# A change to a kernel

A Trainium2 kernel in raw Bass. Each change is traced through the code before it is run; then its result is given, and at the end why.

## The inputs

From the reference program:

~~~python
D_MODEL = 2048
BATCH = 1
SEQ = 256
DEPTH = 2
MLSTM_HEADS = 4
MLSTM_V_DIM = D_MODEL // (2 * MLSTM_HEADS)
MLSTM_QK_DIM = MLSTM_V_DIM // 2
MLSTM_CHUNK = 64
CONV_WIDTH = 4
HEAD_DIM = 64
ATTN_HEADS = D_MODEL // (2 * HEAD_DIM)
KV_HEADS = 4
WINDOW = 128
ATTN_BLOCK = WINDOW
D_FF = 4 * D_MODEL
NORM_EPS = 1e-6
N_MOD = 6
MLSTM_QK_W = MLSTM_HEADS * MLSTM_QK_DIM
MLSTM_V_W = MLSTM_HEADS * MLSTM_V_DIM
ATTN_Q_W = ATTN_HEADS * HEAD_DIM
ATTN_KV_W = KV_HEADS * HEAD_DIM
D_MIX = MLSTM_V_W + ATTN_Q_W
IN_SIZES = (MLSTM_QK_W, MLSTM_QK_W, MLSTM_V_W, MLSTM_V_W, MLSTM_HEADS, MLSTM_HEADS, ATTN_Q_W, ATTN_KV_W, ATTN_KV_W)
D_IN = sum(IN_SIZES)
N_A_LAYERS = DEPTH // 2
N_B_LAYERS = DEPTH - N_A_LAYERS
S5_WIDTH = D_MODEL
S5_GROUP = 16
S5_GROUPS = S5_WIDTH // S5_GROUP
S5_STATE = 64
DT_MIN = 1e-3
DT_MAX = 1e-1
FOX_HEAD_DIM = 128
FOX_HEADS = D_MODEL // FOX_HEAD_DIM
FOX_WIDTH = FOX_HEADS * FOX_HEAD_DIM
Q_BLOCK = 128
RMS_EPS = 1e-6
NEG_INF = -1e30
def setup_inputs(seed=0):
    out = dict(first_inputs(seed))
    for name, value in second_inputs(seed + 1).items():
        if name != "x":
            out[name + "_2"] = value
    return out
def setup_inputs(seed=0):
    import zlib
    import numpy as np
    out = dict(_drawn_inputs(seed))
    spreads = {}
    factors = {'conv_b': 8.0,
     'b_i': 8.0,
     'g_mlstm_head': 3.274,
     'norm_post_2': 3.005,
     's5_a_re_2': 8.0,
     's5_b_glu_2': 8.0,
     'kv_norm_2': 4.75}
    for name, (base, spread) in spreads.items():
        noise = np.random.default_rng([zlib.crc32(name.encode()), seed]).standard_normal(out[name].shape)
        drawn = base * np.exp(spread * noise) if base else spread * noise
        out[name] = jnp.asarray(drawn.astype(out[name].dtype))
    for name, factor in factors.items():
        out[name] = (out[name] * factor).astype(out[name].dtype)
    return out
~~~

## The kernel

This version passes the check below. Parts that the changes do not touch are left out, as marked.

~~~python
import numpy as np
from contextlib import ExitStack
import concourse.bass as bass
from concourse import mybir
F32 = mybir.dt.float32
F32R = mybir.dt.float32r
ALU = mybir.AluOpType
ACT = mybir.ActivationFunctionType
AX = mybir.AxisListType
P = 128
T = 256
KT = 16
D = 2048
BIG = -1e30
RING = 5
EPS = 1e-6
PRE_MIX, POST_MIX, PRE_MLP, POST_MLP, B_ADA, CONV_W, CONV_B, G_HEAD, G_ATT, SINK, GATE_B = (
    0, 16, 32, 48, 64, 160, 192, 200, 208, 216, 232)
PER_LAYER = 234
S5_PRE, S5_POST, S5_D, S5_BGLU, KV_G, FOX_PRE, FOX_POST, C_COL, KV_BF = (
    2 * PER_LAYER + n for n in (0, 16, 32, 48, 64, 80, 96, 112, 128))
N_PRM = 2 * PER_LAYER + 129
IDENT, NDIST, MASKT, MASKF, N_CST = 0, 128, 512, 640, 1024
SLABS = ([("ka", 0), ("ka", 1), ("va", 0), ("va", 1), ("gate", 0)]
# ... lines 25 to 27 left out
class Lane:
    def __init__(self, sem):
        self.sem, self.n, self.items, self.seen = sem, 0, [], {}
    def need(self, waits):
        out = []
        for w in waits:
            if w is None:
                continue
            if isinstance(w, list):
                out += self.need(w)
            elif self.seen.get(id(w[0]), 0) < w[1]:
                self.seen[id(w[0])] = w[1]
                out.append(w)
        return out
    def put(self, fn, *waits, sig=True):
        w = self.need(waits)
        if sig:
            self.n += 1
        self.items.append((w, fn, self.sem if sig else None, 1))
        return (self.sem, self.n)
    def dma(self, fn, sem, value, *waits):
        self.items.append((self.need(waits), fn, sem, 16))
        return (sem, value)
    def last(self):
        return (self.sem, self.n) if self.n else None
    def emit(self, eng):
        for waits, fn, sem, by in self.items:
            for s, v in waits:
                eng.wait_ge(s, v)
            ins = fn(eng)
            if sem is not None:
                ins.then_inc(sem, by)
class Slots:
    def __init__(self, items):
        self.items, self.free, self.order = items, [[] for _ in items], list(range(len(items)))
    def ready(self, n=1):
        return len(self.order) >= n
    def take(self):
        i = self.order.pop(0)
        return i, self.items[i], self.free[i]
    def give(self, i, *tokens):
        self.free[i] = list(tokens)
        self.order.append(i)
def build(nc, d, out):
    ctx = ExitStack()
    with ctx:
# ... lines 74 to 76 left out
        def at(name, shape, off, dt=F32):
            return nc.alloc_sbuf_tensor_at(name, (P, *shape), dt, offset=off)
        def psum(name):
            return ctx.enter_context(nc.psum_tensor(name, [P, 512], F32))
        def sem(name):
            return ctx.enter_context(nc.semaphore(name))
        o = base
        X = at("X", (KT, T), o); o += 16 * kb
        RAW = [at(f"raw{i}", (KT, 128), o + 8 * kb * i) for i in range(RING)]; o += 8 * kb * RING
        WH = [at(f"wh{i}", (KT, 128), o + 8 * kb * i, F32R) for i in range(2)]; o += 16 * kb
        WL = [at(f"wl{i}", (KT, 128), o + 8 * kb * i, F32R) for i in range(2)]; o += 16 * kb
        CST = at("cst", (N_CST,), o); o += 4 * N_CST
        PRM = at("prm", (N_PRM,), o); o += (4 * N_PRM + 63) // 64 * 64
        MOD = at("mod", (12, 16), o); o += 768
        ONES = at("ones", (256,), o); o += 1024
        SM = at("sm", (96,), o); o += 384
        RS = at("rs", (T,), o); o += 1024
        LN = at("ln", (T,), o); o += 1024
        A0 = o
        HH = at("HH", (KT, T), A0, F32R)
        HL = at("HL", (KT, T), A0 + 16 * kb, F32R)
        M = A0 + 32 * kb
        assert M + 92 * kb <= top, (M + 92 * kb, top)
        def m(name, shape, off, dt=F32):
            return at(name, shape, int(M + off * kb), dt)
        BK = [psum(f"bk{i}") for i in range(8)]
# ... lines 103 to 109 left out
        gbank = Slots([0, 1, 2])
        bbank = Slots([3, 4, 5, 6, 7])
        def mm(out_, l, r, start, stop, *waits, sig=False):
            return pe.put(lambda e: e.matmul(out_, l, r, start=start, stop=stop, skip_group_check=True),
                          *waits, sig=sig)
        def tr(out_, in_, *waits, sig=False):
            n = in_.shape[0]
            return pe.put(lambda e: e.transpose(out_, in_, ident[0:n, 0:n]), *waits, sig=sig)
        def fn(out_, in_, f, *waits, **kw):
            return act.put(lambda e: e.activation(out_, in_, f, **kw), *waits)
        def tt(out_, a, b, op, *waits):
            return dve.put(lambda e: e.tensor_tensor(out_, a, b, op), *waits)
        def ts(out_, a, s1, s2, op0, op1, *waits):
            if op1 is None:
                return dve.put(lambda e: e.tensor_scalar(out_, a, s1, None, op0), *waits)
            return dve.put(lambda e: e.tensor_scalar(out_, a, s1, s2, op0, op1), *waits)
        def stt(out_, a, s, b, op0, op1, *waits):
            return dve.put(lambda e: e.scalar_tensor_tensor(out_, a, s, b, op0, op1), *waits)
        def cp(out_, in_, *waits):
            return dve.put(lambda e: e.tensor_copy(out_, in_), *waits)
        def rec(out_, in_, *waits):
            return dve.put(lambda e: e.reciprocal(out_, in_), *waits)
        def bc(ap, n):
            return ap.rearrange("p (a t) -> p a t", a=1).to_broadcast([ap.shape[0], n, ap.shape[1]])
        def fence():
            return [t for t in (pe.last(), act.last(), dve.last()) if t]
        stream = []
        def ada(l, piece):
            return [("ada", d["w_ada"][l, piece, k], (l, piece, k)) for k in range(16)]
        def slabs(w, idx):
            return [("w", w[i], None) for i in idx]
        def blend(a, b):
            out_, n = [], 0
            for i, s in enumerate(a):
                out_.append(s)
                while n < len(b) and (n + 1) * len(a) <= (i + 1) * len(b):
                    out_.append(b[n])
                    n += 1
            return out_ + b[n:]
        SHIFT_A, SCALE_A, GATE_A, SHIFT_M, SCALE_M, GATE_M = range(6)
        stream += ada(0, SCALE_A) + ada(0, SHIFT_A)
        mlp_order = [n for j in range(4) for n in [("u", 16 * j + i) for i in range(16)]
                     + [("d", 16 * j + i) for i in range(16)]]
        for l in range(2):
            stream += blend(slabs(d["w_in"][l], range(37)), ada(l, GATE_A) * (l == 0) + ada(l, SCALE_M))
            stream += blend(slabs(d["w_out"][l], range(16)), ada(l, SHIFT_M))
            up_down = [("w", d["w_up" if k == "u" else "w_down"][l, i], None) for k, i in mlp_order]
            stream += blend(up_down, ada(l, GATE_M) + (ada(1, SCALE_A) + ada(1, SHIFT_A) + ada(1, GATE_A) if l == 0 else []))
        stream += slabs(d["s5_w_in"], range(32))
        stream += slabs(d["s5_w_glu"], range(16))
        stream += slabs(d["s5_w_out"], range(16))
        stream += slabs(d["kv_w"], range(33))
        stream += slabs(d["fox_w_in"], range(32))
        stream += slabs(d["fox_w_out"], range(16))
        raw_free = [[] for _ in range(RING)]
        loaded, staged_at = [0], [0]
        wslots = Slots([0, 1])
        ready = []
        tasks = {"scan": [], "tr": [], "ada": [], "att": [], "mix": []}
        WIDTH = {"scan": 4, "tr": 4, "ada": 1, "att": 2, "mix": 1}
        later = set()
        def load_next():
            n = loaded[0]
            if n >= len(stream):
                return
            loaded[0] += 1
            s = n % RING
            dst = RAW[s][:, :, :].rearrange("p a b -> p (a b)")
            sp.dma(lambda e, dst=dst, src=stream[n][1]: e.dma_start(dst, src), s_raw[s],
                   16 * (n // RING + 1), raw_free[s])
        ACC = m("acc", (D,), 80)
        ROW = m("row", (2, 512), 88)
        acc_tok, acc_read, acc_gen = [None], [True], [None]
        row_n = [0, 0]
        row_free = [None, None]
        mod_ready = {}
        def grab(n=1):
            while not bbank.ready(n):
                yield
            return [bbank.take() for _ in range(n)]
        def finish_ada(l, piece, tok):
            toks = []
            yield True
            for c in range(4):
                (i, b, free), = yield from grab()
                r_ = c % 2
                t = mm(BK[b][0:1, :], ONES[:, 0:1], ACC[:, 512 * c:512 * c + 512], True, True,
                       tok, free, ones_tok, sig=True)
                acc_tok[0] = t
                acc_read[0] = c == 3
                yield
                last = fn(ROW[0:1, r_, :], BK[b][0:1, :], ACT.Copy, t, row_free[r_])
                bbank.give(i, last)
                row_n[r_] += 1
                dst = MOD[32 * c:32 * c + 32, 6 * l + piece, :]
                src = ROW[0:1, r_, :].rearrange("o (p k) -> o p k", k=16)
                t = act.dma(lambda e, dst=dst, src=src: e.dma_start(dst, src), s_row[r_], 16 * row_n[r_], last)
                row_free[r_] = t
                toks.append(t)
            yield
            yield
            col = MOD[:, 6 * l + piece, :]
            b0 = PER_LAYER * l + B_ADA + 16 * piece
            t = tt(col, col, PRM[:, b0:b0 + 16], ALU.add, toks, prm_tok)
            if piece in (SCALE_A, SCALE_M):
                g = PER_LAYER * l + (PRE_MIX if piece == SCALE_A else PRE_MLP)
                t = stt(col, col, 1.0, PRM[:, g:g + 16], ALU.add, ALU.mult, t)
            if piece in (GATE_A, GATE_M):
                g = PER_LAYER * l + (POST_MIX if piece == GATE_A else POST_MLP)
                t = tt(col, col, PRM[:, g:g + 16], ALU.mult, t)
            mod_ready[(l, piece)] = t
        def stage_next():
            n = staged_at[0]
            if n >= len(stream):
                return
            staged_at[0] += 1
            kind, _, key = stream[n]
            s = n % RING
            here = (s_raw[s], 16 * (n // RING + 1))
            if kind == "ada":
                l, piece, k = key
                raw = RAW[s][:, :, :].rearrange("p a b -> p (a b)")
                if k == 0:
                    while not acc_read[0]:
                        pump()
                    t = ts(ACC[:, :], raw, CA[:, 0:1], None, ALU.mult, None, here, ca_tok, acc_tok[0])
                else:
                    t = stt(ACC[:, :], raw, CA[:, k:k + 1], ACC[:, :], ALU.mult, ALU.add, here, dve.last())
                raw_free[s] = [t]
                if k == 15:
                    acc_read[0] = False
                    acc_gen[0] = finish_ada(l, piece, t)
                    tasks["ada"].append(acc_gen[0])
            else:
                i, w, free = wslots.take()
                th = fn(WH[w][:, :, :], RAW[s][:, :, :], ACT.Copy, here, free)
                tl = tt(WL[w][:, :, :], RAW[s][:, :, :], WH[w][:, :, :].bitcast(F32), ALU.subtract, here, th, free)
                raw_free[s] = [th, tl]
                ready.append((i, w, [th, tl]))
            load_next()
        def pump(n=1):
            for r in range(n):
                for kind in tasks:
                    for g in tasks[kind][:WIDTH[kind]]:
                        if r and g in later:
                            continue
                        later.discard(g)
                        try:
                            if next(g):
                                later.add(g)
                        except StopIteration:
                            tasks[kind].remove(g)
        def idle():
            return not any(tasks.values())
        def drain():
            while not idle():
                pump()
        def bank():
            while not bbank.ready():
                pump()
            return bbank.take()
        def want_mod(key):
            while key not in mod_ready:
                n = staged_at[0]
                if acc_read[0] or stream[n][0] == "ada" and stream[n][2][2]:
                    if stream[n][0] == "ada" or wslots.ready():
                        stage_next()
                if not idle():
                    pump()
            return mod_ready[key]
        def gemm(count, xh, xl, xready, evac, each=2, korder=None):
            order = korder or range(KT)
            pending = None
            for n in range(count):
                while not ready:
                    stage_next()
                i, w, wt = ready.pop(0)
# ... lines 287 to 293 left out
                wslots.give(i, t)
                while not ready and staged_at[0] < len(stream):
                    stage_next()
                if pending:
# ... lines 298 to 303 left out
        cst_tok = sp.dma(lambda e: e.dma_start(CST[:, :], d["cst"]), s_cst, 16)
        prm_tok = sp.dma(lambda e: e.dma_start(PRM[:, :], d["prm"]), s_prm, 16)
        for _ in range(RING):
            load_next()
        x_tok = act.dma(lambda e: e.dma_start(Xf, d["x"]), s_tab, 16)
        ones_tok = dve.put(lambda e: e.memset(ONES[:, :], 1.0))
        pe.need([cst_tok, ones_tok])
        pe.items.append(([cst_tok, ones_tok], lambda e: e.wait_ge(s_cst, 16), None, 0))
        CA, CE = SM[:, 16:32], SM[:, 32:48]
        ccol = PRM[:, C_COL:C_COL + 16]
        t = fn(CE, ccol, ACT.Exp, prm_tok, scale=-1.0)
        t = ts(CE, CE, 1.0, None, ALU.add, None, t)
        t = rec(CE, CE, t)
        ca_tok = tt(CA, CE, ccol, ALU.mult, t, prm_tok)
        SQ = m("sq", (KT, T), 60)
        def stats(*waits):
            i, b, free = bank()
            for k in range(KT):
                t = fn(SQ[:, k, :], X[:, k, :], ACT.Square, *waits)
                t = mm(BK[b][:, 0:T], ONES[:, 0:128], SQ[:, k, :], k == 0, k == KT - 1, t, free, sig=k == KT - 1)
            t = rsqrt(RS[:, :], BK[b][:, 0:T], D, LN[:, :], t)
            bbank.give(i, act.last())
            return t
        def rsqrt(out_, in_, n, tmp, *waits):
            t = fn(tmp, in_, ACT.Ln, *waits, scale=1.0 / n, bias=EPSC[:, :])
            return fn(out_, tmp, ACT.Exp, t, scale=-0.5)
# ... lines 330 to 332 left out
        act.items.append((act.need([eps_tok]), lambda e: e.wait_ge(dve.sem, eps_tok[1]), None, 0))
        def scaled(gs, toks, *waits):
            for k in range(KT):
                yield
                toks.append(stt(SQ[:, k, :], X[:, k, :], gs[:, k:k + 1], RS[:, :], ALU.mult, ALU.mult, *waits))
        def to_h(gs, sh, ts_, *waits, early=None):
            toks, hi = [], {}
            for k in range(KT + 2):
                if k < KT:
                    t = early[k] if early else stt(SQ[:, k, :], X[:, k, :], gs[:, k:k + 1], RS[:, :],
                                                   ALU.mult, ALU.mult, ts_, *waits)
                    if sh is None:
                        hi[k] = fn(HH[:, k, :], SQ[:, k, :], ACT.Copy, t, *waits)
                    else:
                        hi[k] = fn(HH[:, k, :], SQ[:, k, :], ACT.Identity, t, *waits, bias=sh[:, k:k + 1])
                if k >= 2:
                    j = k - 2
                    hf = HH[:, j, :].bitcast(F32)
                    if sh is None:
                        t = tt(HL[:, j, :], SQ[:, j, :], hf, ALU.subtract, hi[j])
                    else:
                        t = stt(HL[:, j, :], SQ[:, j, :], sh[:, j:j + 1], hf, ALU.add, ALU.subtract, hi[j])
                    toks.append([hi[j], t])
            return toks
        class Squares:
            def __init__(self, off, name, *waits):
                self.t = [m(f"{name}{i}", (T,), off + i) for i in range(3)]
                self.n, self.tok, self.waits = 0, None, list(waits)
            def add(self, src, *waits, scale=1.0):
                s = self.t[0] if self.n == 0 else self.t[1 + self.n % 2]
                prev = self.tok[1] if self.n > 2 else None
                t = fn(s[:, :], src, ACT.Square, *waits, prev, self.waits, scale=scale)
                if self.n:
                    u = tt(self.t[0][:, :], self.t[0][:, :], s[:, :], ALU.add, t, self.tok[0])
                    self.tok = [u, self.tok[0]]
                else:
                    self.tok = [t, None]
                self.n += 1
                return t
        def add_y(Y, gg, gtok, sq, *waits, norm=True):
            i, b, free = bank()
            t = mm(BK[b][:, 0:T], ONES[:, 0:128], sq.t[0][:, :], True, True, sq.tok[0], free, sig=True)
            t0 = rsqrt(RS[:, :], BK[b][:, 0:T], D, LN[:, :], t, *waits)
            bbank.give(i, t0)
            i, b, free = bank()
            st, xs = [], []
            for k in range(KT + 1):
# ... lines 380 to 382 left out
                if k:
# ... lines 384 to 386 left out
                    if norm:
                        t = fn(SQ[:, j, :], X[:, j, :], ACT.Square, t)
                        t = mm(BK[b][:, 0:T], ONES[:, 0:128], SQ[:, j, :], j == 0, j == KT - 1, t, free,
                               sig=j == KT - 1)
            if norm:
                t = rsqrt(RS[:, :], BK[b][:, 0:T], D, LN[:, :], t, st[-1])
            bbank.give(i, t)
            return xs, t
        def split(hi, lo, src, *waits):
            th = fn(hi, src, ACT.Copy, *waits)
            tl = tt(lo, src, hi.bitcast(F32), ALU.subtract, th, *waits)
            return [th, tl]
        QA = m("qa", (8, T), 0)
        QAL = m("qal", (8, T), 0, F32R)
        KA = m("ka", (2, T), 8)
        VA = m("va", (2, T), 10)
        QM = m("qm", (4, T), 12)
        KM = m("km", (4, T), 16)
        VM = m("vm", (2, 1024), 20)
        OS = m("os", (8, T), 28)
        OSL = m("osl", (8, T), 28, F32R)
        AHI = m("ahi", (8, T), 36, F32R)
        MHI = m("mhi", (8, T), 44, F32R)
        S0 = 52
        Y1 = m("y1", (KT, T), 12)
        CV = [m(f"cv{i}", (3 + T,), S0 + 1.125 * i) for i in range(2)]
        CO = [m(f"co{i}", (T,), S0 + 2.25 + i) for i in range(2)]
        TV = [m(f"tv{i}", (T,), S0 + 4.25 + i) for i in range(2)]
        EV = [m(f"ev{i}", (T,), S0 + 6.25 + i) for i in range(2)]
        GI = m("gi", (T,), S0 + 8.25)
        GF = m("gf", (T,), S0 + 9.25)
        GT = m("gt", (T,), S0 + 10.25)
        GR = m("gr", (2, T), S0 + 11.25)
        AC = m("ac", (2, 4), S0 + 13.25)
        DN, EM = GF, GT
        E0 = m("e0", (384,), S0 + 13.5)
        HN = m("hn", (2, T), S0 + 15)
        HS = m("hs", (2, T), S0 + 17)
        MF = m("mf", (8, T), 44)
        HG = m("hg", (2, T), 20)
        TA = [[m(f"ta{i}{j}", (384,), S0 + 19 + 3 * i + 1.5 * j) for j in range(2)] for i in range(2)]
        ASS = m("ass", (T,), S0 + 25)
        ARS = m("ars", (T,), S0 + 26)
        def transposed(dst, src, got, *waits):
            yield True
            yield True
            (i, b, free), = yield from grab()
            tr(BK[b][:, 0:128], src[:, 0:128], *waits, free)
            t = tr(BK[b][:, 128:256], src[:, 128:256], sig=True)
            yield
            t = cp(dst, BK[b][:, 0:256].rearrange("p (a f) -> p a f", a=2), t)
            bbank.give(i, t)
            got(t)
        def fetch(table, key):
            while key not in table:
                pump()
            return table[key]
        def await_(table, *keys):
            while not all(key in table for key in keys):
                yield
        def conv_evac(l, n, ps, t, slot, dst, fr):
            cv, co, ev = CV[slot], CO[slot], EV[slot]
            w0 = PER_LAYER * l + CONV_W + 4 * n
            b0 = PER_LAYER * l + CONV_B + n
            t = fn(cv[:, 3:3 + T], ps, ACT.Copy, t, fr)
            free = t
            t = ts(co[:, :], cv[:, 0:T], PRM[:, w0:w0 + 1], PRM[:, b0:b0 + 1], ALU.mult, ALU.add, t)
            for j in range(1, 4):
                t = stt(co[:, :], cv[:, j:j + T], PRM[:, w0 + j:w0 + j + 1], co[:, :], ALU.mult, ALU.add, t)
            t = fn(ev[:, :], co[:, :], ACT.Tanh, t, scale=0.5)
            t = stt(dst, ev[:, :], 1.0, co[:, :], ALU.add, ALU.mult, t)
            return free, t
        def mixer(l, xtok, start_tok):
# ... lines 460 to 466 left out
            def evac(n, ps, t):
# ... lines 468 to 471 left out
                elif kind in ("va", "v"):
                    s = i % 2
                    prev = fetch(tokv, last_tv[s]) if last_tv[s] else None
                    r = fn(TV[s][:, :], ps, ACT.Copy, t, prev, start_tok)
                    dst = VA if kind == "va" else VM
                    last_tv[s] = (kind, i)
                    tasks["tr"].append(transposed(dst[:, :, 128 * i:128 * i + 128], TV[s],
                                                  lambda t, key=(kind, i): tokv.update({key: t}), r))
                    if kind == "v" and s:
                        tasks["mix"].append(mlstm(i // 2))
                elif kind == "qa":
# ... lines 483 to 491 left out
                elif kind in ("q", "k"):
                    s = int(kind == "k")
                    dst = KM[:, i, :] if s else QM[:, i, :]
                    r, slot_tok[s] = conv_evac(l, i + 4 * s, ps, t, s, dst, slot_tok[s])
                    tokv[kind, i] = slot_tok[s]
                else:
                    r = tokv["os", i] = fn(OS[:, i, :], ps, ACT.Tanh, t, start_tok, scale=0.5)
                    if i % 2:
                        tasks["mix"].append(gated(i // 2))
                return r
            def gates(t):
                gi, gf, gt = GI[0:4, :], GF[0:4, :], GT[0:4, :]
                t = ts(gi, gi, PRM[0:4, prm + GATE_B:prm + GATE_B + 1], None, ALU.add, None, t)
                t = ts(gf, gf, PRM[0:4, prm + GATE_B + 1:prm + GATE_B + 2], None, ALU.add, None, t)
                t = fn(gt, gf, ACT.Abs, t)
                t = fn(gt, gt, ACT.Exp, t, scale=-1.0)
                t = fn(gt, gt, ACT.Ln, t, bias=1.0)
                t = stt(gf, gf, 0.0, gt, ALU.min, ALU.subtract, t)
                t = dve.put(lambda e: e.tensor_tensor_scan(gt, ONES[0:4, :], gf, 0.0, ALU.mult, ALU.add), t)
                t = tt(gi, gi, gt, ALU.subtract, t)
                t = dve.put(lambda e: e.tensor_tensor_scan(gf, ONES[0:4, :], gi, 0.0, ALU.mult, ALU.max), t)
                a_tok = t
                t = ts(GR[0:4, 0, :], gf, -1.0, None, ALU.mult, None, t)
# ... lines 515 to 519 left out
                yield True
                (i, b, free), = yield from grab()
                tr(BK[b][:, 0:4], GI[0:4, 0:128], a_tok, free)
                t = tr(BK[b][:, 4:8], GI[0:4, 128:256], sig=True)
                yield
                t = cp(AC[:, :, :], BK[b][:, 0:8].rearrange("p (a h) -> p a h", a=2), t)
                bbank.give(i, t)
                tokv["acol"] = t
            def attention(pair, i):
                tile = 4 * pair + i
                u = tile % 2
                TT = TA[u]
                x0 = 64 + 16 * u
                yield from await_(tokv, ("va", 0), ("va", 1))
                wait = [tokv["qa", tile], tokv["ka", pair], tokv["va", 0], tokv["va", 1]]
                mx, nm, rs, es = (SM[:, x0 + 4 * n:x0 + 4 * n + 4] for n in range(4))
                prev = tokv.get(("att", u))
                held = yield from grab(2)
                st = []
                for par in range(2):
# ... lines 540 to 545 left out
                for par in range(2):
# ... lines 547 to 549 left out
                    t = stt(TT[par][:, :], CST[:, NDIST:NDIST + 384], slope, BK[b][:, 0:384],
                            ALU.mult, ALU.add, st[par], prev, start_tok)
                    bbank.give(bi, t)
                for par in range(2):
                    for j, q in ((0, slice(0, 256)), (1, slice(256, 384))):
# ... lines 555 to 557 left out
                for par in range(2):
                    head = (2 * pair + par) * 4 + i
                    sk = PRM[:, prm + SINK + head:prm + SINK + head + 1]
                    t2 = ts(nm[:, 2 * par:2 * par + 2], mx[:, 2 * par:2 * par + 2], 0.125, sk,
                            ALU.mult, ALU.max, t, prev)
                tm = ts(nm, nm, -1.0, None, ALU.mult, None, t2)
                yield
                for par in range(2):
                    head = (2 * pair + par) * 4 + i
                    sk = PRM[:, prm + SINK + head:prm + SINK + head + 1]
                    for blk, s in ((0, slice(0, 256)), (1, slice(256, 384))):
                        c = 2 * par + blk
# ... lines 570 to 579 left out
                yield True
                held = yield from grab(2)
                st = []
                for par in range(2):
# ... lines 584 to 588 left out
                c1 = fn(TT[0][:, :], BK[held[0][1]][:, 0:384], ACT.Copy, st[0])
                bbank.give(held[0][0], c1)
                c2 = cp(TT[1][:, :], BK[held[1][1]][:, 0:384], st[1])
                bbank.give(held[1][0], c2)
                yield True
                (bo, bout, free), = yield from grab()
                for par in range(2):
                    v = slice((2 * pair + par) * 64, (2 * pair + par) * 64 + 64)
# ... lines 597 to 600 left out
                q = fn(QA[:, tile, :], BK[bout][:, 0:256], ACT.Copy, t)
                bbank.give(bo, q)
                if tile == 0:
                    t = fn(ASS[:, :], QA[:, tile, :], ACT.Square, q, start_tok)
                    tokv["ass"] = t
                else:
                    t = fn(TT[0][:, 0:256], QA[:, tile, :], ACT.Square, q)
                    yield
                    t = tokv["ass"] = tt(ASS[:, :], ASS[:, :], TT[0][:, 0:256], ALU.add, t, tokv["ass"])
                tokv["att", u] = t
            def att_norm():
                while ("att", 1) not in tokv or len(tasks["att"]) > 1:
                    yield
                (i, b, free), = yield from grab()
                t = mm(BK[b][:, 0:T], ONES[:, 0:128], ASS[:, :], True, True,
                       tokv["ass"], tokv["att", 0], tokv["att", 1], free, sig=True)
                yield
                t0 = rsqrt(ARS[:, :], BK[b][:, 0:T], 1024, ARS[:, :], t, start_tok)
                bbank.give(i, t0)
                yield
                for k in range(8):
                    c = prm + G_ATT + k
                    t = stt(QA[:, k, :], QA[:, k, :], PRM[:, c:c + 1], ARS[:, :], ALU.mult, ALU.mult, t0)
                    yield
                    tokv["a_hl", k] = split(AHI[:, k, :], QAL[:, k, :], QA[:, k, :], t, start_tok)
            def mlstm(h):
                yield from await_(tokv, "acol", ("v", 2 * h), ("v", 2 * h + 1))
                (i1, b1, f1), (i2, b2, f2) = yield from grab(2)
                rowb = mm(BK[b1][:, :], ident[0:4, h:h + 1].to_broadcast([4, 128]),
                          GR[0:4, :, :].rearrange("p a t -> p (a t)"), True, True, tokv["rows"], f1, sig=True)
# ... lines 631 to 642 left out
                t = fn(E0[:, 128:256], BK[b1][:, 128:256], ACT.Exp, t, bias=AC[:, 0, h:h + 1])
                bbank.give(i1, t)
                fn(E0[:, 0:128], E0[:, 0:128], ACT.Exp)
                t = fn(E0[:, 256:384], E0[:, 256:384], ACT.Exp)
                yield
                t = stt(E0[:, :], sc[:, 0:384], 0.25 * 128.0 ** -0.5, E0[:, :], ALU.mult, ALU.mult, t, st)
                bbank.give(i2, t)
                yield True
                (i3, b3, f3), (i4, b4, f4) = yield from grab(2)
                for j in range(2):
                    v = slice(256 * h + 128 * j, 256 * h + 128 * j + 128)
# ... lines 654 to 656 left out
                    nt = mm(BK[b3][:, o0 + 128:o0 + 256], VM[:, 1, v], E0[:, 256:384], False, True, sig=True)
                mm(BK[b4][:, 0:256], ONES[:, 0:128], E0[:, 0:256], True, False, f4)
                t = mm(BK[b4][:, 128:256], ONES[:, 0:128], E0[:, 256:384], False, True, sig=True)
                yield
                t = fn(DN[:, :], BK[b4][:, 0:256], ACT.Abs, t, prev, tokv["rows"])
                bbank.give(i4, t)
                yield
                t = tt(DN[:, :], DN[:, :], EM[:, :], ALU.max, t, em)
                t = rec(DN[:, :], DN[:, :], t)
                hn = tt(HN[:, :, :], BK[b3][:, :].rearrange("p (a t) -> p a t", a=2), bc(DN[:, :], 2),
                        ALU.mult, t, nt, prev)
                bbank.give(i3, hn)
                yield
                t = fn(HS[:, :, :], HN[:, :, :], ACT.Square, hn)
                yield True
                (i4, b4, f4), = yield from grab()
                mm(BK[b4][:, 0:256], ONES[:, 0:128], HS[:, 0, :], True, False, t, f4)
                t = mm(BK[b4][:, 0:256], ONES[:, 0:128], HS[:, 1, :], False, True, sig=True)
                yield
                t = fn(DN[:, :], BK[b4][:, 0:256], ACT.Ln, t, hn, scale=4.0 / 256, bias=EPSC4)
                t = fn(DN[:, :], DN[:, :], ACT.Exp, t, scale=-0.5)
                bbank.give(i4, t)
                yield
                for j in range(2):
                    c = prm + G_HEAD + 2 * h + j
                    t1 = stt(MF[:, 2 * h + j, :], HN[:, j, :], PRM[:, c:c + 1], DN[:, :],
                             ALU.mult, ALU.mult, t, start_tok)
                tokv["m_done"] = tokv["mf", h] = t1
            def gated(h):
                while ("mf", h) not in tokv:
                    yield
                q = slice(2 * h, 2 * h + 2)
                t = stt(HG[:, :, :], OS[:, q, :], 1.0, MF[:, q, :], ALU.add, ALU.mult, tokv["mf", h],
                        tokv["os", 2 * h], tokv["os", 2 * h + 1], tokv.get("hg"))
                yield
                tokv["m_hl", h] = split(MHI[:, q, :], OSL[:, q, :], HG[:, :, :], t, start_tok)
                tokv["hg"] = tokv["m_hl", h][1]
            return evac, tokv
        AP_ = m("ap", (12, 64), 0)
        CR = m("cr", (2, 64, 16), 4)
        CT = [m(f"ct{i}", (64, 16), 65 + 4 * i) for i in range(3)]
# ... lines 698 to 700 left out
        def over_c(ap):
            return ap.rearrange("p (g c) -> p g c", c=1).to_broadcast([P, 64, 16])
        def parameters(f):
# ... lines 704 to 711 left out
            TWO_PI = 2.0 * np.pi
# ... lines 713 to 715 left out
            MAGIC = float(1.5 * 2 ** 23)
            def reduced(dst, src, add, *waits):
                t = ts(t8, src, add, 1.0 / TWO_PI, ALU.add, ALU.mult, *waits)
                t = ts(t8, t8, MAGIC, None, ALU.add, None, t)
                t = ts(t8, t8, -MAGIC, None, ALU.add, None, t)
                t = stt(dst, t8, -C1, src, ALU.mult, ALU.add, t)
                t = stt(dst, t8, -C2_, dst, ALU.mult, ALU.add, t)
                t = stt(dst, t8, -C3_, dst, ALU.mult, ALU.add, t)
                t = ts(dst, dst, add, float(np.float32(np.pi) - np.float32(2e-7)), ALU.add, ALU.min, t)
                return ts(dst, dst, -float(np.float32(np.pi) - np.float32(2e-7)), None, ALU.max, None, t)
# ... lines 726 to 761 left out
        HBH = m("hbh", (KT, T), 28, F32R)
        HBL = m("hbl", (KT, T), 44, F32R)
        UR = [m(f"ur{i}", (T,), 60 + i) for i in range(2)]
        def first_layer(l, x_ready):
            t0 = x_ready
            want_mod((l, SCALE_A))
            want_mod((l, SHIFT_A))
            gs, sh, gg = (MOD[:, 6 * l + p_, :] for p_ in (SCALE_A, SHIFT_A, GATE_A))
            xt = to_h(gs, sh, [mod_ready[l, SCALE_A], mod_ready[l, SHIFT_A]], t0)
            start = fence()
            evac, tokv = mixer(l, xt, start)
# ... lines 773 to 775 left out
            def xh(k):
                return MHI[:, k, :] if k < 8 else AHI[:, k - 8, :]
            def xl(k):
                return OSL[:, k, :] if k < 8 else QAL[:, k - 8, :]
            def xr(k):
                return tokv["m_hl", k // 2] if k < 8 else tokv["a_hl", k - 8]
            f = fence()
            yt = []
            sq = Squares(62, f"ya{l}", f)
            def yevac(n, ps, t):
                yt.append(fn(Y1[:, n, :], ps, ACT.Copy, t, f))
                return sq.add(ps, t)
# ... lines 788 to 791 left out
            want_mod((l, SHIFT_M))
            gs, sh, gg = (MOD[:, 6 * l + p_, :] for p_ in (SCALE_M, SHIFT_M, GATE_M))
            xt = to_h(gs, sh, [mod_ready[l, SCALE_M], mod_ready[l, SHIFT_M]], t0)
            f = fence()
# ... lines 796 to 802 left out
            def up_evac(n, ps, t):
                i, u, free = ur.take()
                r = fn(u[:, :], ps, ACT.Relu, t, free, pe_done[0])
                t1 = tt(u[:, :], u[:, :], u[:, :], ALU.mult, r)
                ht[n] = split(HBH[:, n, :], HBL[:, n, :], u[:, :], t1, pe_done[0])
                ur.give(i, *ht[n])
                return r
            def down_evac(n, ps, t):
                if yprev[n] is None:
                    yprev[n] = fn(Y1[:, n, :], ps, ACT.Copy, t, f)
                else:
                    yprev[n] = tt(Y1[:, n, :], ps, Y1[:, n, :], ALU.add, t, yprev[n])
                if j_now[0] == 3:
                    sq2.add(Y1[:, n, :], yprev[n])
                return yprev[n]
# ... lines 818 to 830 left out
        H = m("Hst", (129, 2, 64), 0)
        C1 = m("c1", (2, 64, 16), 12)
        C2 = m("c2", (64, 16), 20)
        CC = m("cc", (2, 64, 2, 32), 24)
        BT = [m(f"bt{i}", (2, 128), 56 + i) for i in range(2)]
        MASKB = m("maskb", (128,), 58)
        U = m("u", (KT, T), 64.5)
        K0 = m("k0", (KT, 128), 80.5)
        TAB = m("tab", (2, 2, 64), 88.5)
        PR = m("pr", (2, 2, 64), 89.5)
        SS = m("ss", (2, 64), 90.5)
        AT = m("atr", (256,), 91)
        Z = at("z", (KT, T), base)
        BS = [at(f"bs{i}", (2, 128), base + i * kb) for i in range(3)]
        AB = [at(f"ab{i}", (2, 128), base + (3 + i) * kb) for i in range(3)]
        AQ = [at(f"aq{i}", (2, 2, 128), base + (6 + 2 * i) * kb) for i in range(2)]
        SEL = [at(f"sel{i}", (4, 32), base + 10 * kb + 512 * i) for i in range(2)]
        CL = at("cl", (2, 64, 2, 32), A0)
        x_keep = nc.dram_tensor("x_keep", (P, KT, T), F32, kind="Internal").ap()
        c_keep = nc.dram_tensor("c_keep", (4, P, 2, 16, 2, 32), F32, kind="Internal").ap()
        s_keep, s_cc = sem("s_keep"), sem("s_cc")
        f0 = fence()
        mask_tok = sp.dma(lambda e: e.dma_start(MASKB[:, :], d["s5_mask"]), s_tab, 64, f0)
        xt = to_h(PRM[:, S5_PRE:S5_PRE + 16], None, None, xt_, f0)
        f = fence()
        x_kept = sp.dma(lambda e: e.dma_start(x_keep, Xf), s_keep, 16, f)
        uz = {}
        def u_evac(n, ps, t):
            uz[n] = fn(U[:, n, :], ps, ACT.Copy, t, f)
            return uz[n]
        def tables():
# ... lines 862 to 868 left out
            s5["tab"] = ts(TAB[:, 1, 1, :], t10, -2.0, None, ALU.mult, None)
            def blocks(kind, src, t):
                for gh in range(2):
                    yield
                    for ri in range(2):
                        t = fn(CC[64 * gh:64 * gh + 64, kind, :, ri, 16 * gh:16 * gh + 16],
                               src[64 * gh:64 * gh + 64, ri, :, :], ACT.Copy, t)
                return t
            btf, btn = [None, None], [0, 0]
            def load_bt(q):
                j = q % 2
                btn[j] += 16
                return sp.dma(lambda e: e.dma_start(BT[j][:, :, :], d["s5_bt"][q]), s_bt[j], btn[j], btf[j], f)
            bt_tok = [load_bt(0), load_bt(1)]
            zt = [None, None]
            for kind in range(2):
                for c in range(4):
                    yield
                    zt[kind] = dve.put(lambda e, kind=kind, c=c: e.memset(
                        CC[:, kind, 16 * c:16 * c + 16, :, :], 0.0), f)
                if not kind:
                    s5["cb"] = yield from blocks(0, CR, [zt[0], s5["c"]])
            yield
            t = tt(C1[:, 0, :, :], cre, over_c(cs), ALU.mult, f, s5["c"])
# ... lines 893 to 902 left out
            yield
            t = yield from blocks(1, C1, [t, zt[1]])
            yield True
            (i, b, free), = yield from grab()
            tr(BK[b][0:64, 0:128], cs, s5["a"], free)
            t2 = tr(BK[b][0:64, 128:256], sn, sig=True)
            yield
            s5["at"] = fn(AT[0:64, :], BK[b][0:64, 0:256], ACT.Copy, t2, f)
            bbank.give(i, s5["at"])
            for q in range(16):
                j = q % 2
                if q % 4 == 1:
                    c = q // 4
                    s5["cc"] = act.dma(lambda e, c=c: e.dma_start(c_keep[c], CC[:, :, 16 * c:16 * c + 16, :, :]),
                                       s_cc, 16 * (c + 1), t)
                (i, b, free), = yield from grab()
                for ri in range(2):
                    t1 = mm(BK[b][:, 0:128], BT[j][:, ri, :], CC[:, 0, 4 * q:4 * q + 4, ri, :], ri == 0, ri == 1,
# ... lines 921 to 925 left out
                s5["k0"] = tt(K0[:, q, :], BK[b][:, 0:128], MASKB[:, :], ALU.mult, t1, mask_tok, f)
                bbank.give(i, s5["k0"])
                yield True
            s5["end"] = fence()
# ... lines 930 to 939 left out
        def load_b(q):
# ... lines 941 to 952 left out
            t = tt(aq[:, 1, :, :], a2, bc(BS[b_][:, 1, :], 2), ALU.mult)
            bbank.give(gi_, t)
            tt(AB[b_][:, 0, :], aq[:, 0, 0, :], aq[:, 1, 1, :], ALU.subtract, t, free)
            t = tt(AB[b_][:, 1, :], aq[:, 0, 1, :], aq[:, 1, 0, :], ALU.add)
            aq_free[q % 2] = t
            return i, b_, [bt, t]
        PARTS = ((0, 16), (16, 40), (40, 64))
        def scan(g0, g1, t):
            g = slice(g0, g1)
            n = g1 - g0
            for s in range(1, 128):
                src = H[:, s, :, g].rearrange("p (a r) g -> p a r g", a=1).to_broadcast([P, 2, 2, n])
                t = tt(PR[:, :, :, g], TAB[:, :, :, g], src, ALU.mult, t, s5["tab"])
                yield
                t = tt(SS[:, :, g], PR[:, 0, :, g], PR[:, 1, ::-1, g], ALU.add, t)
                yield
                t = tt(H[:, s + 1, :, g], H[:, s + 1, :, g], SS[:, :, g], ALU.add, t)
                yield
            s5["h", g0] = t
        nxt = load_b(0)
        for q in range(16):
# ... lines 974 to 976 left out
            for w in range(4):
# ... lines 978 to 984 left out
                x_done = fn(H[:, 1:129, :, gt].rearrange("p t r -> p r t"),
                            BK[bk][:, 0:256].rearrange("p (r t) -> p r t", r=2), ACT.Copy, last, f)
                bbank.give(gi_, x_done)
                pump(6)
            bs.give(i, last)
# ... lines 990 to 993 left out
        def z_evac(n, ps, t):
            r = fn(Z[:, n, :], ps, ACT.Tanh, t, fz, scale=0.5)
            uz[16 + n] = stt(Z[:, n, :], Z[:, n, :], 1.0, ps, ALU.add, ALU.mult, r)
            return uz[16 + n]
# ... lines 998 to 1003 left out
        for q in range(16):
# ... lines 1005 to 1015 left out
            u2 = U[:, q, :].rearrange("p (b e) -> p e b", e=2)
            t = stt(u2, u2, PRM[:, S5_D + q:S5_D + q + 1], ps[:, 0:256].rearrange("p (e b) -> p e b", e=2),
                    ALU.mult, ALU.add, last)
            bbank.give(gi_, t)
            uy.append(fn(U[:, q, :], U[:, q, :], ACT.Gelu_apprx_tanh, t))
        ff = fence()
        yt = [split(HH[:, q, :], HL[:, q, :], U[:, q, :], uy[q], ff) for q in range(16)]
        GOH = m("goh", (KT, T), 32, F32R)
        GOL = m("gol", (KT, T), 0, F32R)
        Y2 = m("y2", (KT, T), 16)
        NB = m("nb", (16,), 88.5)
        nb = ts(NB[:, :], PRM[:, S5_BGLU:S5_BGLU + 16], 0.5, None, ALU.mult, None, ff)
        ff = fence()
        go = {}
        ZF = [m(f"zf{i}", (T,), 90 + i) for i in range(2)]
        ze = Slots(ZF)
        def glu_evac(n, ps, t):
            i, e_, free = ze.take()
            r = fn(e_[:, :], ps, ACT.Tanh, t, free, ff, nb, scale=0.5, bias=NB[:, n:n + 1])
            t1 = stt(e_[:, :], e_[:, :], 1.0, U[:, n, :], ALU.add, ALU.mult, r)
            t1 = tt(e_[:, :], e_[:, :], Z[:, n, :], ALU.mult, t1)
            go[n] = split(GOH[:, n, :], GOL[:, n, :], e_[:, :], t1, ff)
            ze.give(i, *go[n])
            return r
# ... lines 1040 to 1043 left out
        def y2_evac(n, ps, t):
            y2t.append(fn(Y2[:, n, :], ps, ACT.Copy, t, ff, scale=0.25))
            return sq.add(ps, t, scale=0.25)
        gemm(16, lambda k: GOH[:, k, :], lambda k: GOL[:, k, :], lambda k: go[k], y2_evac)
        _, t0 = add_y(Y2, PRM[:, S5_POST:S5_POST + 16], None, sq, fence(), x_back)
        KF = m("kf", (KT, T), 0)
        VF = m("vf", (2, D), 16)
        QF = m("qf", (KT, T), 32)
        ZZ = m("zz", (KT, T), 48)
        FOL = m("fol", (KT, T), 48, F32R)
        FOH = m("foh", (KT, T), 64, F32R)
        FV = [m(f"fv{i}", (T,), 80 + i) for i in range(2)]
        FE = [m(f"fe{i}", (T,), 82 + i) for i in range(2)]
        CG = m("cg", (T,), 84)
        CN = m("cn", (T,), 85)
        TF = [m(f"tf{i}", (384,), 86 + 1.5 * i) for i in range(2)]
        PF = [m(f"pf{i}", (384,), 89 + 1.5 * i) for i in range(2)]
        XF = SM[:, 64:80]
        Y3 = m("y3", (KT, T), 0)
        xt = to_h(PRM[:, KV_G:KV_G + 16], None, None, t0)
        f = fence()
        kv = {}
        def kv_evac(n, ps, t):
            if n == 0:
                r = cp(CG[0:16, :], ps[0:16, :], t, f)
                t1 = ts(CG[0:16, :], CG[0:16, :], PRM[0:16, KV_BF:KV_BF + 1], None, ALU.add, None, r)
                t1 = fn(CN[0:16, :], CG[0:16, :], ACT.Abs, t1)
                t1 = fn(CN[0:16, :], CN[0:16, :], ACT.Exp, t1, scale=-1.0)
                t1 = fn(CN[0:16, :], CN[0:16, :], ACT.Ln, t1, bias=1.0)
                t1 = stt(CG[0:16, :], CG[0:16, :], 0.0, CN[0:16, :], ALU.min, ALU.subtract, t1)
                t1 = dve.put(lambda e: e.tensor_tensor_scan(CN[0:16, :], ONES[0:16, :], CG[0:16, :], 0.0,
                                                            ALU.mult, ALU.add), t1)
                kv["c"] = ts(CN[0:16, :], CN[0:16, :], -(128.0 ** 0.5), None, ALU.mult, None, t1)
# ... lines 1077 to 1082 left out
            s = n % 2
            prev = fetch(kv, ("v", n - 2)) if n > 1 else None
            r = fn(FV[s][:, :], ps, ACT.Copy, t, prev, f)
            tasks["tr"].append(transposed(VF[:, :, 128 * n:128 * n + 128], FV[s],
                                          lambda t, n=n: kv.update({("v", n): t}), r))
            return r
        early = []
        tasks["mix"].append(scaled(PRM[:, FOX_PRE:FOX_PRE + 16], early, f))
        kv_pe = gemm(33, lambda k: HH[:, k, :], lambda k: HL[:, k, :], lambda k: xt[k], kv_evac)
        xt = to_h(None, None, None, kv_pe, early=early)
        f = fence()
        fe = Slots(FE)
        def fox(h):
            scale = 128.0 ** -0.5
            yield from await_(kv, ("v", h))
            wait = [kv["k", h], kv["q", h], kv["c"], kv["v", h]]
            s = h % 2
            tf, pf = TF[s], PF[s]
            x4 = XF[:, 4 * s:4 * s + 4]
            (i, b, free), = yield from grab()
            row = ident[0:16, h:h + 1].to_broadcast([16, 128])
            mm(BK[b][:, 0:256], QF[:, h, 128:256], KF[:, h, :], True, False, *wait, free)
# ... lines 1105 to 1110 left out
            t = tt(tf[:, :], BK[b][:, 0:384], mk, ALU.add, t, prev, f)
            bbank.give(i, t)
            t = dve.put(lambda e: e.tensor_reduce(x4[:, 0:1], tf[:, 0:256], AX.X, ALU.max), t)
            t = dve.put(lambda e: e.tensor_reduce(x4[:, 1:2], tf[:, 256:384], AX.X, ALU.max))
# ... lines 1115 to 1123 left out
            yield True
            (i, b, free), = yield from grab()
            tr(BK[b][:, 0:128], pf[:, 256:384], t, free)
            tr(BK[b][:, 128:256], pf[:, 0:128])
# ... lines 1128 to 1140 left out
        def qz_evac(n, ps, t):
            if n < 16:
                kv["q", n] = fn(QF[:, n, :], ps, ACT.Copy, t, f)
                tasks["att"].append(fox(n))
                return kv["q", n]
            n -= 16
            i, e_, free = fe.take()
            r = fn(e_[:, :], ps, ACT.Tanh, t, free, f, scale=0.5)
            kv["z", n] = stt(ZZ[:, n, :], e_[:, :], 1.0, ps, ALU.add, ALU.mult, r)
            fe.give(i, kv["z", n])
            return kv["z", n]
# ... lines 1152 to 1161 left out
        def y3_evac(n, ps, t):
            y3t.append(fn(Y3[:, n, :], ps, ACT.Copy, t, ff, scale=0.5))
            return sq.add(ps, t, scale=0.5)
# ... lines 1165 to 1172 left out
            def _(e):
                sp.emit(e)
            @block.scalar
            def _(e):
                act.emit(e)
            @block.vector
            def _(e):
                dve.emit(e)
            @block.tensor
            def _(e):
                pe.emit(e)
# ... lines 1184 to 1199 left out
def head_columns():
    cols = []
    for pair in range(2):
        for i in range(4):
            for par in range(2):
                head = (2 * pair + par) * 4 + i
                cols += list(range(64 * head, 64 * head + 64))
    return np.array(cols)
def slab(w):
    k, n = w.shape
    a = w.reshape(k // D, KT, P, n // 128, 128).transpose(0, 3, 2, 1, 4)
    return np.ascontiguousarray(a).reshape(k // D * (n // 128), P, KT * 128)
def col(v):
    return v.reshape(-1, P).T
def layout(i):
# ... lines 1215 to 1262 left out
    def states(a):
        return a.reshape(64, 2, 64).transpose(1, 2, 0).reshape(P, 64)
# ... lines 1265 to 1286 left out
def kernel(**inputs):
    import concourse.bacc as _bacc
    from concourse.bass_utils import run_bass_kernel_spmd as _run
    arrays = layout({k: np.asarray(v) for k, v in inputs.items()})
    nc = _bacc.Bacc("TRN2", target_bir_lowering=False, num_devices=1, dynamic_dma_scratch_size=1024)
    d = {k: nc.dram_tensor(f"in_{k}", v.shape, F32, kind="ExternalInput").ap() for k, v in arrays.items()}
    out = nc.dram_tensor("out_x", (P, KT, T), F32, kind="ExternalOutput").ap()
    build(nc, d, out)
    r = _run(nc, [{f"in_{k}": v for k, v in arrays.items()}], core_ids=[0])
    got = r.results[0]["out_x"]
    return np.ascontiguousarray(np.asarray(got).transpose(1, 0, 2).reshape(D, T).T)[None]
~~~

## The check

Each version is built for the chip and then run in the instruction-level simulator with its race detector on. The run must end, and the outputs must be finite and agree with the reference within bounds. A version can fail by a data race, a semaphore race, a deadlock, NaN or inf, wrong values, a read of memory that it has not written, or a refusal by the build. The simulator fills memory that was never written with NaN and refuses most reads of bytes that still belong to an earlier tile.

## Change 1, to the kernel above

~~~diff
--- before.py
+++ after.py
@@ -189,8 +189,18 @@
             return [bbank.take() for _ in range(n)]
         def finish_ada(l, piece, tok):
             toks = []
-            yield True
-            for c in range(4):
+            col = MOD[:, 6 * l + piece, :]
+            total, direct = col, l == 0 and piece in (SCALE_A, SHIFT_A)
+            if direct:
+                (i, b, free), = yield from grab()
+                for k in range(16):
+                    t = mm(BK[b][:, k:k + 1], ACC[:, k::16], ONES[:, 0:1], True, True, tok, free, ones_tok,
+                           sig=k == 15)
+                acc_tok[0] = t
+                acc_read[0] = True
+                total, toks = BK[b][:, 0:16], t
+            for c in range(4 * direct, 4):
+                yield True
                 (i, b, free), = yield from grab()
                 r_ = c % 2
                 t = mm(BK[b][0:1, :], ONES[:, 0:1], ACC[:, 512 * c:512 * c + 512], True, True,
@@ -206,11 +216,13 @@
                 t = act.dma(lambda e, dst=dst, src=src: e.dma_start(dst, src), s_row[r_], 16 * row_n[r_], last)
                 row_free[r_] = t
                 toks.append(t)
-            yield
-            yield
-            col = MOD[:, 6 * l + piece, :]
+            if not direct:
+                yield
+                yield
             b0 = PER_LAYER * l + B_ADA + 16 * piece
-            t = tt(col, col, PRM[:, b0:b0 + 16], ALU.add, toks, prm_tok)
+            t = tt(col, total, PRM[:, b0:b0 + 16], ALU.add, toks, prm_tok)
+            if direct:
+                bbank.give(i, t)
             if piece in (SCALE_A, SCALE_M):
                 g = PER_LAYER * l + (PRE_MIX if piece == SCALE_A else PRE_MLP)
                 t = stt(col, col, 1.0, PRM[:, g:g + 16], ALU.add, ALU.mult, t)
~~~

### Trace

1. The diff, hunk by hunk.
 - Hunk 1 moves `col` to the top of `finish_ada` and adds `total` and `direct`. For `direct`, sixteen matmuls go from `ACC[:, k::16]` and `ONES[:, 0:1]` to columns 0..15 of one `bbank` bank, with `acc_tok` and `acc_read` set there. The loop becomes `range(4 * direct, 4)`, with `yield True` inside each trip.
 - Hunk 2 puts the two bare yields under `not direct`, makes the bias add read `total`, and gives the bank back after that add.
 - No buffer, semaphore or allocation is added.

2. Are the right numbers formed? The old path sums `ACC` over partitions into a row of 2048. Trip c copies elements 512c..512c+511 to `MOD[32 * c:32 * c + 32, ...]` with `"o (p k) -> o p k", k=16`. Element j = 16p + k therefore lands in partition p, column k. The new matmul is lhsT.T @ rhs with lhsT = `ACC[:, k::16]`, so output partition m is the sum over partitions of `ACC[:, 16m + k]`. With k=0, m runs over columns 0, 16, ..., 2032, which is 128. With k=7 the columns are 7..2039. With k=15 they are 15..2047, again 128 and the last in bounds. Output column k, partition m equals `MOD[m, k]`. The map is identical.

3. Are the shapes and operands legal? Stationary is [128,128] fp32 with a 64-byte step along the partition. Moving is [128,1] fp32. Output is [128,1] fp32 in PSUM at byte 4k, all inside one bank. The partition dimension of every operand comes from dim 0. Strided slices of handles are used elsewhere (`PR[:, 1, ::-1, g]`). The Trainium skill does not state a minimum moving width, and its issue-gap table begins at N = 1, so one column is admitted.

4. Sixteen matmuls each have start=True in one bank. Does a later start damage an earlier column? By the Trainium skill's PSUM page, `first_mm` clears the written bits over the bank and quadrants, not the data, and unwritten bytes stay readable. Each column is a complete one-matmul sum, so nothing accumulates after its bit is cleared. Column 0 written at k=0 survives the fifteen later clears. Only columns 0..15 are read, and all are written.

5. Are the reads of `ACC` ordered? `tok` is the DVE token of the k=15 `stt`, and that chain waits `dve.last()` at every step. All sixteen matmuls carry `tok`, and the lane emits the wait once, ahead of the first. `ones_tok` is carried too. The next group's write is `ts(ACC[:, :], raw, ..., here, ca_tok, acc_tok[0])`, where `acc_tok[0]` is the PE token of k=15. MATMULs complete in program order, as the TensorE page says, so that token covers the earlier fifteen.

6. Is the bank safe? `free` holds the former reader's tokens and is waited by PE. The bias add takes `toks`, now the tuple t; `need` receives a tuple and compares it as one wait. DVE reads PSUM only after matmul 15. `bbank.give(i, t)` is called before t is rebound by the `stt`, so the token is that of the PSUM reader. `i` and `b` are not overwritten, since `range(4, 4)` is empty. No yield stands between the grab and the give, so no other task can receive the bank in between.

7. Is the add legal? `tt(col, total, PRM[...])` has one PSUM input and one SBUF input, each [128,16] fp32 and both starting at partition 0, with output in SBUF. A VectorE instruction may take one tensor from PSUM. `col` is no longer read before it is written: the first toucher of `MOD[:, piece, :]` in the direct case is this write. For SCALE_A the following `stt` waits t and reads what the add wrote. For SHIFT_A the add is final.

8. Are consumers of `MOD` still ordered? `to_h` gives `mod_ready[l, SCALE_A]` and `mod_ready[l, SHIFT_A]` to the DVE `stt`. The ACT bias read of `sh` follows that `stt`'s token, whose value on the one DVE semaphore is later than the shift add. For later pieces the DMA tokens remain in `toks`.

9. Control flow, first pieces. `want_mod((0, SCALE_A))` stages stream 0..15. At k=15 `acc_read` becomes False and the generator is queued. The following `pump()` runs it, and if a bank is ready it finishes with StopIteration, is removed, and sets `acc_read` True and `mod_ready[(0, 1)]`. Otherwise `grab` yields and the next pump retries. Then stream 16..31 stages for SHIFT_A, with `acc_read` True at its k=0. The same happens at n=31.

10. Control flow, the other pieces, say GATE_A of layer 0. Trip 0 yields True holding nothing, then grabs, multiplies, yields, copies and sends the row DMA. Trips 1, 2 and 3 now yield True before grabbing. No bank is held across that yield. `acc_read` becomes True only at c=3, so `while not acc_read[0]: pump()` simply takes more rounds, and round r=0 never skips a task in `later`. Could two finishers mix? Width for "ada" is 1, so they run in order, and SHIFT_M being ready implies SCALE_M is.

11. Semaphore counts after removal of eight early DMAs. Both `row_n` entries begin at 0 and rise only with a DMA. The first remaining use of row 0 sets 16, trip 2 sets 32; row 1 likewise. The `ROW` write on ACT waits `row_free[r_]`, the former DMA's full count, so each slot has one DMA in flight. The initial `row_free` of None is right, since nothing used `ROW` before. No fixed total of `s_row` appears in the printed lines.

12. Does the longer finishing time let `ACC` or `ROW` outlive its region? `ACC` occupies 80..88 and `ROW` 88..92; printed mixer buffers end at S0+27 = 79, and `Y1`, `HBH`, `HBL`, `UR` lie below 80. The S5 buffers at 80.5 and above come after layer 1. Its gates are fetched in left-out parts of `first_layer`, which are unchanged; a fetch through `want_mod` would pump till ready. The left-out parts of `gemm` and `add_y` decide nothing about the new accesses.

13. Weighing: the index map, bank hold, waits and counts all close. The riskiest new access is DVE reading sixteen separately started PSUM columns; `sig=k == 15` with `toks = t` orders it, and the clear-bits-not-data rule keeps the values. A small doubt remains over one-column fp32 matmuls and the left-out consumers. The forecast is that the version agrees with the reference.

Verdict before the run: it passes the check (chance of passing: 90 in 100).

### Result

The version passed the check.

## Why change 1 passed

A near version was refused by the build:

~~~text
AssertionError: tensor_tensor partition size mismatch: AP[0] has 128 partitions, AP[1] has 1 partitions
  line 1190, in build: @block.vector
  line 1192, in _: dve.emit(e)
  line 57, in emit: ins = fn(eng)
  line 121, in <lambda>: return dve.put(lambda e: e.tensor_tensor(out_, a, b, op), *waits)
~~~

From that version to this one:

~~~diff
--- before.py
+++ after.py
@@ -191,6 +191,6 @@
             toks = []
             col = MOD[:, 6 * l + piece, :]
-            src = col
-            if l == 0 and piece in (SCALE_A, SHIFT_A):
+            total, direct = col, l == 0 and piece in (SCALE_A, SHIFT_A)
+            if direct:
                 (i, b, free), = yield from grab()
                 for k in range(16):
@@ -199,6 +199,6 @@
                 acc_tok[0] = t
                 acc_read[0] = True
-                src, toks = BK[b][:, 0:16], t
-            for c in range(0 if src is col else 4, 4):
+                total, toks = BK[b][:, 0:16], t
+            for c in range(4 * direct, 4):
                 yield True
                 (i, b, free), = yield from grab()
@@ -217,10 +217,10 @@
                 row_free[r_] = t
                 toks.append(t)
-            if src is col:
+            if not direct:
                 yield
                 yield
             b0 = PER_LAYER * l + B_ADA + 16 * piece
-            t = tt(col, src, PRM[:, b0:b0 + 16], ALU.add, toks, prm_tok)
-            if src is not col:
+            t = tt(col, total, PRM[:, b0:b0 + 16], ALU.add, toks, prm_tok)
+            if direct:
                 bbank.give(i, t)
             if piece in (SCALE_A, SCALE_M):
~~~

The easiest break is the first operand of the bias add for later pieces. The `for c` loop rebinds `src` to `ROW[0:1, r_, :].rearrange(...)`, so a name chosen before the loop must not be `src`. This version uses `total` and tests `direct`, neither of which the loop assigns. `t = tt(col, total, ...)` therefore reads `col` with 128 partitions for every piece that takes the row path.

The near version set `src = col`, looped, then called `tt(col, src, ...)`. After four trips `src` was the one-partition `ROW` view. The message "AP[0] has 128 partitions, AP[1] has 1 partitions" fits that, though it does not name the piece. By the code, `if src is col` also skipped the two yields, and `if src is not col` gave back a bank already given. Both happened while the instructions were being listed; the refusal came later, at emission, so their effect was never simulated. The partition-size rule comes from the message.

For the direct pieces, each column is one complete product. The PSUM skill page says `first_mm` clears bits, not data, so column 0 survives the fifteen later starts. `sig=k == 15` orders the vector read, since matmuls complete in program order (TensorE page). `give` takes the reader's token before the `stt` rebinds `t`. The simulator pass settles nothing about the chip.

The trace in hindsight. The forecast was right, resting mainly on steps 2, 4 and 6. Step 5 is false in "that chain waits `dve.last()` at every step": the k=0 `ts` waits `acc_tok[0]` instead, so fifteen of the sixteen steps wait `dve.last()`. `tok` still covers the chain. Step 6 checks that `i` and `b` are not overwritten on the direct path, but no step asks whether `total` survives the four-trip loop on the other path, which is where the near version broke. The result settles, for build and simulator, the doubt in step 13 over one-column fp32 matmuls. Step 12 leans on left-out gate fetches in `first_layer`; the passing run shows no fault there.

To carry over. When a value chosen before an existing loop is used or tested after it, check that the loop body does not assign the same name, on the path that runs the loop as well as on the new one.
